# A change to a kernel

A Trainium2 kernel in raw Bass for eight cores. Each change is traced through the code before it is run; then its result is given, and at the end why.

## The inputs

From the reference program:

~~~python
D_MODEL = 1024
BATCH = 8
SEQ = 2048
DEPTH = 1
DEC_BATCH = 128
DEC_SEQ = 1
MIX_WIDTH = 2 * D_MODEL
CONV_CH = MIX_WIDTH // 2
CONV_GROUPS = 16
SHORT_CONV_W = 3
SSM_CH = MIX_WIDTH - CONV_CH
SSM_HEAD_DIM = 64
SSM_HEADS = SSM_CH // SSM_HEAD_DIM
SSM_GROUPS = 2
SSM_STATE = 128
SSM_CONV_W = 4
SSM_CHUNK = 128
XBC_CH = SSM_CH + 2 * SSM_GROUPS * SSM_STATE
IN_COLS = 3 * CONV_CH + SSM_CH + XBC_CH + SSM_HEADS
D_FF = 4 * D_MODEL
ALPHA = (2 * DEPTH) ** 0.25
BETA = (8 * DEPTH) ** -0.25
LN_EPS = 1e-5
RMS_EPS = 1e-5
def setup_inputs(seed: int = 0) -> dict:
    key = jax.random.key(seed)
    ks = jax.random.split(key, 32)
    f32 = jnp.float32
    nrm = lambda k, shape, s: jax.random.normal(k, shape, f32) * s
    dt0 = jnp.exp(jax.random.uniform(ks[20], (DEPTH, SSM_HEADS), f32, np.log(1e-3), np.log(1e-1)))
    return {
        'x_prompt': nrm(ks[0], (BATCH, SEQ, D_MODEL), 1.0),
        'x_sample': nrm(ks[1], (DEC_BATCH, DEC_SEQ, D_MODEL), 1.0),
        'state_conv': nrm(ks[2], (DEPTH, DEC_BATCH, SHORT_CONV_W - 1, CONV_CH), 1.0),
        'state_ssm_conv': nrm(ks[3], (DEPTH, DEC_BATCH, SSM_CONV_W - 1, XBC_CH), 1.0),
        'state_ssm': nrm(ks[4], (DEPTH, DEC_BATCH, SSM_HEADS, SSM_HEAD_DIM, SSM_STATE), 0.1),
        'c_prompt': nrm(ks[5], (BATCH, D_MODEL), 1.0),
        'c_sample': nrm(ks[6], (DEC_BATCH, D_MODEL), 1.0),
        'w_ada': nrm(ks[7], (DEPTH, D_MODEL, 6 * D_MODEL), 0.1 * D_MODEL ** -0.5),
        'b_ada': nrm(ks[8], (DEPTH, 6 * D_MODEL), 0.01),
        'w_in': nrm(ks[9], (DEPTH, D_MODEL, IN_COLS), D_MODEL ** -0.5),
        'conv_w': nrm(ks[10], (DEPTH, SHORT_CONV_W, CONV_CH), SHORT_CONV_W ** -0.5),
        'conv_norm_w': 1.0 + nrm(ks[11], (DEPTH, CONV_CH), 0.02),
        'ssm_conv_w': nrm(ks[12], (DEPTH, SSM_CONV_W, XBC_CH), SSM_CONV_W ** -0.5),
        'ssm_conv_b': nrm(ks[13], (DEPTH, XBC_CH), 0.01),
        'dt_bias': dt0 + jnp.log(-jnp.expm1(-dt0)),
        'a_log': jnp.log(jax.random.uniform(ks[14], (DEPTH, SSM_HEADS), f32, 1.0, 16.0)),
        'd_skip': 1.0 + nrm(ks[15], (DEPTH, SSM_HEADS), 0.02),
        'ssm_norm_w': 1.0 + nrm(ks[16], (DEPTH, SSM_CH), 0.02),
        'w_out': nrm(ks[17], (DEPTH, MIX_WIDTH, D_MODEL), BETA * MIX_WIDTH ** -0.5),
        'ln1_g': 1.0 + nrm(ks[18], (DEPTH, D_MODEL), 0.02),
        'ln1_b': nrm(ks[19], (DEPTH, D_MODEL), 0.01),
        'w_up': nrm(ks[21], (DEPTH, D_MODEL, D_FF), D_MODEL ** -0.5),
        'w_down': nrm(ks[22], (DEPTH, D_FF, D_MODEL), BETA * D_FF ** -0.5),
        'ln2_g': 1.0 + nrm(ks[23], (DEPTH, D_MODEL), 0.02),
        'ln2_b': nrm(ks[24], (DEPTH, D_MODEL), 0.01),
    }
~~~

## The kernel

This version passes the check below. Parts that the changes do not touch are left out, as marked.

~~~python
import numpy as np
from contextlib import ExitStack
import concourse.bass as bass
import concourse.mybir as mybir
from concourse.bass_utils import run_bass_kernel_spmd
F32 = mybir.dt.float32
BF16 = mybir.dt.bfloat16
AF = mybir.ActivationFunctionType
ALU = mybir.AluOpType
AX = mybir.AxisListType
T = 2048
NS = 16
NTOK = T + NS
# ... lines 14 to 16 left out
NSLOT = 5
TILES = [(0, 512), (512, 512), (1024, 512), (1536, 512), (2048, 16)]
ORDER1 = [(0, 512), (512, 512), (1024, 512), (2048, 16), (1536, 512)]
ORDER2 = [(2048, 16), (0, 512), (512, 512), (1024, 512), (1536, 256), (1792, 256)]
V_BADA, V_CW, V_CNW, V_SCW, V_SCB = 0, 48, 72, 80, 128
V_L1G, V_L1B, V_L2G, V_L2B = 140, 148, 156, 164
V_DCH, V_ALCH, V_DTBCH, V_SNWCH = 172, 180, 188, 196
V_ALB, V_DTB, V_DSB = 204, 220, 236
NV = 252
C_ID, C_MLE, C_MGT, C_BONES, C_ONES, C_SEL = 0, 128, 256, 384, 512, 640
NC_ = 656
MASKED = -1e30
def bc(ap, shape):
    return ap.broadcast_to(shape)
def mm(pe, out, pairs):
    last = None
    for i, (l, m) in enumerate(pairs):
        last = pe.matmul(out, lhsT=l, rhs=m, start=(i == 0), stop=(i == len(pairs) - 1))
    return last
def heads(ap):
    return ap.rearrange("p (h x) -> p h x", x=64)
def build_program():
    nc = bass.Bass("TRN2", target_bir_lowering=False)
    din = lambda n, sh: nc.dram_tensor(n, sh, F32, kind="ExternalInput").ap()
    dout = lambda n, sh: nc.dram_tensor(n, sh, F32, kind="ExternalOutput").ap()
    xT_d = din("xT", [4, 128, 4096])
    xsT_d = din("xsT", [1024, NS])
    cT_d = din("cT", [1024, 17])
# ... lines 45 to 51 stand in the diff
    yT_d = dout("yT", [4, 128, 4096])
    ysT_d = dout("ysT", [1024, NS])
    ncp_d = dout("ncp", [128, 16])
    nscp_d = dout("nscp", [128, 36])
    nsp_d = dout("nsp", [128, 1024])
    ncs_d = dout("ncs", [128, 8 * NS * 2])
    nscs_d = dout("nscs", [128, 12 * NS * 3])
    nss_d = dout("nss", [NS, 128, 1024])
    with ExitStack() as es:
        sem = lambda n: es.enter_context(nc.semaphore(n))
        sb = lambda n, sh, dt=F32: es.enter_context(nc.sbuf_tensor("s_" + n, sh, dt))
        R1 = sb("R1", [128, 16 * NTOK], BF16)
# ... lines 64 to 66 left out
        vecs = sb("vecs", [128, NV])
        cst = sb("cst", [128, NC_])
        mod = sb("mod", [128, 48, 17])
        cTf = sb("cTf", [128, 8, 17])
        cTb = sb("cTb", [128, 8, 17], BF16)
        xs = sb("xs", [128, 8, NS])
        identb = sb("identb", [128, 128], BF16)
        bonesb = sb("bonesb", [128, 128], BF16)
        onesb = sb("onesb", [128, 128], BF16)
        DI = sb("DI", [128, 8, 128], BF16)
        maskb = sb("maskb", [128, 4, 128], BF16)
        dtb = sb("dtb", [128, 5, 256])
        zsS = sb("zsS", [128, 8, NS])
        aneg = sb("aneg", [128, 16])
        anegch = sb("anegch", [128, 8])
        wdt = sb("wdt", [128, 8, 16], BF16)
# ... lines 83 to 85 left out
        nscp_sb = sb("nscp_sb", [128, 12, 3])
        stc = sb("stc", [128, 8, NS, 2])
        stsc = sb("stsc", [128, 12, NS, 3])
        ncs_sb = sb("ncs_sb", [128, 8, NS, 2])
        nscs_sb = sb("nscs_sb", [128, 12, NS, 3])
# ... lines 91 to 98 stand in the diff
        R1f = R1.bitcast(F32)
        Ub32 = U.bitcast(F32)
        r2f = lambda off, n: R2[:, off:off + n]
        r2b = lambda off, n: R2b[:, 2 * off:2 * off + n]
        ident = cst[:, C_ID:C_ID + 128]
        mle = cst[:, C_MLE:C_MLE + 128]
        mgt = cst[:, C_MGT:C_MGT + 128]
        ones = cst[:, C_ONES:C_ONES + 128]
        blocks = []
# ... lines 108 to 122 stand in the diff
        for cb, h in ((1, 1), (2, 0), (2, 1), (3, 0), (3, 1)):
            B_OUT[cb, h] = addblk(D_OUT + 2 * cb + h)
        B_UP, B_DN = [], []
        for q in range(4):
            B_UP.append([addblk(D_MLP + 8 * q + i) for i in range(4)])
            B_DN.append([addblk(D_MLP + 8 * q + 4 + i) for i in range(4)])
        late_before = [8 + sum(LATE_ADA[:n]) for n in range(7)]
        late_end = [8] + [B_XBC[n + 1] for n in range(5)]
        d_vecs, d_cst, d_cT, d_xs, d_stc, d_stsc, d_wdt = (sem("d_" + n) for n in ("vecs", "cst", "cT", "xs", "stc", "stsc", "wdt"))
        d_w = [sem(f"d_w{i}") for i in range(NSLOT)]
        d_xin = [sem(f"d_xin{i}") for i in range(4)]
        d_st = [sem(f"d_st{i}") for i in range(4)]
        d_nss = [sem(f"d_nss{i}") for i in range(4)]
        d_out = sem("d_out")
        d_wo = [sem(f"d_wo{i}") for i in range(3)]
# ... lines 138 to 145 stand in the diff
        a_xt, a_btok, a_E, a_L, a_sbf, a_th, a_sq, a_rs = (sem(n) for n in ("a_xt", "a_btok", "a_E", "a_L", "a_sbf", "a_th", "a_sq", "a_rs"))
        v_xd, v_m, v_sadd, v_z, v_gate, v_fin, v_s0 = (sem(n) for n in ("v_xd", "v_m", "v_sadd", "v_z", "v_gate", "v_fin", "v_s0"))
        l_xw, l_ce, l_dec = sem("l_xw"), sem("l_ce"), sem("l_dec")
        sm_dve, sm_act, p_sT, v_rj, p_bcj, l_sd, v_st, p_zs, zs_ok, p_sn = (sem(n) for n in ("sm_dve", "sm_act", "p_sT", "v_rj", "p_bcj", "l_sd", "v_st", "p_zs", "zs_ok", "p_sn"))
        p_g, p_h, p_b, p_q, a_gcs, a_cB, a_sqc, a_rsc, v_pf, v_cA, v_gb, v_ymc, v_cz, l_ncp, l_ncs = (
            sem(n) for n in ("p_g", "p_h", "p_b", "p_q", "a_gcs", "a_cB", "a_sqc", "a_rsc", "v_pf", "v_cA", "v_gb", "v_ymc", "v_cz", "l_ncp", "l_ncs"))
        mm_o, v_xs, v_dns = (sem(n) for n in ("mm_o", "v_xs", "v_dns"))
        LN = [dict((n, sem(f"{n}{j}")) for n in ("v_x", "a_lsq", "p_mean", "p_msq", "v_stat", "a_rstd", "v_ln", "l_ln", "a_ln", "v_sv")) for j in range(2)]
        mm_up, a_rl, v_h, mm_dn, v_res = sem("mm_up"), sem("a_rl"), sem("v_h"), sem("mm_dn"), sem("v_res")
# ... lines 155 to 162 stand in the diff
        Btok = [R1[:, 5120 + i * 256:5376 + i * 256] for i in range(2)]
        A3 = R1[:, 5632:6400].rearrange("p (c x) -> p c x", x=48)
        acs3 = R1[0:48, 6400:8448]
        sqp = R1[:, 8448:10496].rearrange("p (k t) -> p k t", t=256)
        Lq = [R1f[:, 5248 + i * 512:5760 + i * 512].rearrange("p (h s) -> p h s", s=128) for i in range(2)]
        Eq = [R1f[:, 6272 + i * 512:6784 + i * 512].rearrange("p (h s) -> p h s", s=128) for i in range(2)]
        th = R1f[:, 7296:7808].rearrange("p (k t) -> p k t", t=256)
        zs = [r2f(4096 + i * 2048, 2048).rearrange("p (k t) -> p k t", t=256) for i in range(2)]
        sel = r2b(8192, 2048)[0:48, :].rearrange("p (h s) -> p h s", s=128)
        nsel = r2b(9216, 2048)[0:48, :].rearrange("p (h s) -> p h s", s=128)
        Mh = [r2b(10240 + i * 1024, 2048).rearrange("p (h s) -> p h s", s=128) for i in range(2)]
        CE = [r2b(12288 + i * 1024, 2048).rearrange("p (h s) -> p h s", s=128) for i in range(2)]
# ... lines 175 to 181 stand in the diff
        sqs = r2b(1024, 128).rearrange("p (k j) -> p k j", j=NS)
        BCtok = r2f(1088, 512)
        rhsj = [r2f(1600 + i * 512, 512) for i in range(2)]
        T1s = r2f(2624, 1024)
        Stb = [r2f(3648 + i * 1024, 1024).rearrange("p (k n) -> p k n", n=128) for i in range(4)]
        pful = [r2f(i * 2052, 2050) for i in range(2)]
        gcs = [r2f(4104 + i * 512, 512) for i in range(2)]
        cA = [r2f(5128 + i * 512, 512) for i in range(3)]
        cB = [r2f(6664 + i * 512, 512) for i in range(2)]
        gbcv = [r2f(7688 + i * 512, 512) for i in range(3)]
        sqb = [r2b(9224 + i * 256, 512) for i in range(3)]
        rsq = [r2f(9992 + i * 512, 512) for i in range(2)]
# ... lines 194 to 204 left out
        Vv = R1[:, 0:8 * NTOK].rearrange("p (k t) -> p k t", t=NTOK)
        HQ = R1[:, 8 * NTOK:16 * NTOK].rearrange("p (k t) -> p k t", t=NTOK)
        ysTr = ysT_d.rearrange("(k p) t -> p k t", p=128)
        iters = [(kb, cc, i) for kb in range(4) for cc in range(2) for i in range(5)]
        NI = len(iters)
        taps_before = [sum(2 if i < 4 else 3 for (_, _, i) in iters[:s]) for s in range(NI + 1)]
        full_before = [sum(1 for (_, _, i) in iters[:s] if i < 4) for s in range(NI + 1)]
        used_up = {}
# ... lines 213 to 221 stand in the diff
            for b, s in zip(B_CONV[kb], (p_g, p_h, p_b)):
                used_up[b] = (s, 10 * (kb + 1))
        for (cb, h), b in B_OUT.items():
            used_up[b] = (mm_o, 32 + 2 * (cb + 1))
        for q in range(4):
            for n in range(4):
                used_up[B_UP[q][n]] = (mm_up, 40 * q + 10 * (n + 1))
                used_up[B_DN[q][n]] = (mm_dn, 40 * q + 10 * (n + 1))
# ... lines 230 to 241 left out
        loaded = lambda b: (d_w[b % NSLOT], 16 * (b // NSLOT + 1))
        wslot = lambda b: ring[b % NSLOT]
        col = lambda b, kk, cc: wslot(b)[:, kk, cc * 128:(cc + 1) * 128]
        def load_blocks(pool, b0, b1):
            for b in range(b0, b1):
                if b >= NSLOT:
                    pool.wait_ge(*used_up[b - NSLOT])
                pool.dma_start(out=wslot(b)[:, :, :], in_=blocks[b]).then_inc(d_w[b % NSLOT], 16)
        def pe_program(pe):
            def modulation(blk0, blk1):
                for c in range(2 * blk0, 2 * blk1):
# ... lines 253 to 259 stand in the diff
            modulation(0, 8)
            for kx in range(12):
# ... lines 262 to 311 stand in the diff
                for j in range(4):
                    last = pe.matmul(pb[2][:, j * 128:(j + 1) * 128], lhsT=sel[:, 4 * q + j, :], rhs=acs3[:, c * 128:(c + 1) * 128], start=True, stop=True)
                last.then_inc(p_row, 1)
            def segs(c, q):
                if 4 * c + q >= 1:
                    pe.wait_ge(a_L, 4 * c + q)
                pe.matmul(pb[3][:, :], lhsT=identb[:], rhs=maskb[:], start=True, stop=False)
                pe.matmul(pb[3][:, :], lhsT=acs3[:, c * 128:(c + 1) * 128], rhs=nsel[:, 4 * q:4 * q + 4, :], start=False, stop=False)
                for j in range(4):
                    last = pe.matmul(pb[3][:, j * 128:(j + 1) * 128], lhsT=sel[:, 4 * q + j, :], rhs=acs3[:, c * 128:(c + 1) * 128], start=False, stop=(j == 3))
                last.then_inc(p_seg, 1)
            def gate_proj(c, u):
# ... lines 324 to 330 left out
                for cc in range(2):
                    last = mm(pe, pb[7][:, cc * 256:(cc + 1) * 256], [(col(B_Z[ku], kk, cc), Uv[:, kk, (c // 2) * 256:(c // 2 + 1) * 256]) for kk in range(8)])
# ... lines 333 to 338 left out
            def out_heads(m, g):
# ... lines 340 to 344 left out
                for kx in range(4 * g, 4 * g + 4):
                    cs = slice((kx % 4) * 128, (kx % 4 + 1) * 128)
                    pe.matmul(pb[4 + g][:, cs], lhsT=DI[:, kx, :], rhs=ymix[:, 8 + kx, m * 128:(m + 1) * 128], start=True, stop=False)
                    for h2 in range(2):
                        h = 2 * kx + h2
                        hs, ps = slice(h * 64, (h + 1) * 64), slice(h2 * 64, (h2 + 1) * 64)
                        pe.matmul(pb[4 + g][ps, cs], lhsT=xdt[m % 2][:, hs], rhs=Mh[m % 2][:, h, :], start=False, stop=False)
                        last = pe.matmul(pb[4 + g][ps, cs], lhsT=Sbf[:, hs], rhs=CE[m % 2][:, h, :], start=False, stop=True)
                last.then_inc(p_y, 1)
            for c in range(18):
                m = c - 1
                if c < 16:
# ... lines 357 to 359 left out
                    for kx in range(8):
                        last = pe.transpose(out=pbb[0][:, kx * 128:(kx + 1) * 128], in_=ymix[:, 8 + kx, ts_], identity=identb[:])
# ... lines 362 to 364 left out
                    for g in range(2):
                        last = pe.transpose(out=pbb[1][:, 512 + g * 128:512 + (g + 1) * 128], in_=BCT[:, g, ts_], identity=identb[:])
# ... lines 367 to 369 left out
                    for g in range(2):
                        last = pe.matmul(pb[1][:, g * 128:(g + 1) * 128], lhsT=BCT[:, g, ts_], rhs=BCT[:, 2 + g, ts_], start=True, stop=True)
# ... lines 372 to 381 left out
                if c >= 3 and c % 2 == 1:
# ... lines 383 to 386 left out
                    for g in range(2):
                        last = mm(pe, pb[7][:, g * 256:(g + 1) * 256], [(onesb[:], sqp[:, 4 * g + kk, :]) for kk in range(4)])
# ... lines 389 to 393 left out
                if c == 16:
                    pe.wait_ge(v_z, 32)
                    for k in range(8):
                        last = mm(pe, pb[7][:, k * 16:(k + 1) * 16], [(col(B_Z[k // 2], kk, k % 2), Uv[:, kk, T:NTOK]) for kk in range(8)])
                    last.then_inc(p_zs, 1)
                if 1 <= c <= 16:
                    state(m, 1)
                    out_heads(m, 1)
# ... lines 402 to 408 stand in the diff
            last.then_inc(p_sT, 1)
            for j in range(NS):
                pe.wait_ge(v_rj, j + 1)
                if j >= 7:
                    pe.wait_ge(v_st, 4 * (j - 7) + 3)
                mm(pe, pb[1 + j % 7][:, :], [(ones[0:16, :], rhsj[j % 2][0:16, :])]).then_inc(p_bcj, 1)
            pe.wait_ge(sm_act, 7)
            pe.wait_ge(v_st, 4 * NS)
            for g in range(2):
                last = mm(pe, pb[1][:, g * 16:(g + 1) * 16], [(onesb[:], sqs[:, 4 * g + kk, :]) for kk in range(4)])
            last.then_inc(p_sn, 1)
# ... lines 420 to 501 left out
        def act_program(act):
            A = lambda out, in_, func=AF.Copy, **kw: act.activation(out=out, in_=in_, func=func, **kw)
            act.wait_ge(d_cT, 16)
            A(cTb[:], cTf[:]).then_inc(c_act, 1)
            act.wait_ge(d_cst, 16)
            A(identb[:], ident).then_inc(c_act, 1)
            A(bonesb[:], cst[:, C_BONES:C_BONES + 128]).then_inc(c_act, 1)
            A(onesb[:], ones).then_inc(c_act, 1)
            act.wait_ge(d_vecs, 16)
            A(aneg[:], vecs[:, V_ALB:V_ALB + 16], AF.Exp).then_inc(c_act, 1)
            A(anegch[:], vecs[:, V_ALCH:V_ALCH + 8], AF.Exp).then_inc(c_act, 1)
            act.wait_ge(modv, 2)
            for i in range(4):
# ... lines 515 to 564 stand in the diff
                if Q >= 2:
                    act.wait_ge(l_ce, Q - 1)
                A(Eq[q % 2], pb[2][:, :].rearrange("p (h s) -> p h s", s=128), AF.Exp).then_inc(a_E, 1)
            def exp_segs(c, q):
# ... lines 569 to 572 left out
                A(Lq[q % 2], pb[3][:, :].rearrange("p (h s) -> p h s", s=128), AF.Exp).then_inc(a_L, 1)
# ... lines 574 to 719 left out
            def ln2_out(p, kk):
                t0, n = ORDER2[p]
                act.wait_ge(LN[1]["l_ln"], 8 * p + kk + 1)
                A(X1(kk, t0, n), lt1[(8 * p + kk) % 4][:, 0:n], AF.Identity, scale=vecs[:, V_L2G + kk:V_L2G + kk + 1],
                  bias=vecs[:, V_L2B + kk:V_L2B + kk + 1]).then_inc(LN[1]["a_ln"], 1)
# ... lines 725 to 734 left out
        def dve_program(dve):
            def tt(out, in0, in1, op):
                return dve.tensor_tensor(out=out, in0=in0, in1=in1, op=op)
            def ts(out, in0, s1, s2=None, op0=ALU.mult, op1=None):
                if op1 is None:
                    return dve.tensor_scalar(out=out, in0=in0, scalar1=s1, scalar2=None, op0=op0)
                return dve.tensor_scalar(out=out, in0=in0, scalar1=s1, scalar2=s2, op0=op0, op1=op1)
            def stt(out, in0, s, in1, op0=ALU.mult, op1=ALU.add):
                return dve.scalar_tensor_tensor(out=out, in0=in0, scalar=s, in1=in1, op0=op0, op1=op1)
            dve.wait_ge(d_cst, 16)
            dve.wait_ge(d_vecs, 16)
            for kx in range(8):
                last = ts(DI[:, kx, :], ident, vecs[:, V_DCH + kx:V_DCH + kx + 1])
            last.then_inc(c_dve, 1)
            ts(maskb[:], bc(cst[:, C_MGT:C_MGT + 128].unsqueeze(1), [128, 4, 128]), MASKED).then_inc(c_dve, 1)
# ... lines 750 to 759 stand in the diff
            dve.wait_ge(modv, 2)
            for i in range(4):
                dve.wait_ge(d_xin[i], 16)
                for kk in range(1, 8, 2):
                    ts(Uv[:, kk, i * 512:(i + 1) * 512], xin[i][:, kk, :], mod[:, 8 + kk, 0:1], mod[:, kk, 0:1], ALU.mult, ALU.add).then_inc(u_dve, 1)
                if i == 0:
                    dve.wait_ge(d_xs, 16)
# ... lines 767 to 798 stand in the diff
            ts(mod[:, 32:40, :], mod[:, 32:40, :], 1.0, op0=ALU.add).then_inc(modv, 1)
            ts(mod[:, 16:24, :], mod[:, 16:24, :], 1.0, 1.0 / ALPHA, op0=ALU.add, op1=ALU.mult).then_inc(modv, 1)
            ts(mod[:, 40:48, :], mod[:, 40:48, :], 1.0, 1.0 / ALPHA, op0=ALU.add, op1=ALU.mult).then_inc(modv, 1)
            dve.wait_ge(modv, 7)
            tt(A2[:], vecs[:, V_L1G:V_L1G + 8], mod[:, 32:40, 0], ALU.mult).then_inc(modv, 1)
# ... lines 804 to 839 stand in the diff
                for kx in range(kx0, kx0 + 4):
                    stt(ymix[:, 8 + kx, P * 256:(P + 1) * 256], zs[P % 2][:, kx, :], vecs[:, V_SNWCH + kx:V_SNWCH + kx + 1], rstdp[:, kx // 4, :],
                        ALU.mult, ALU.mult).then_inc(v_fin, 1)
            def gate_silu(c, u):
# ... lines 844 to 848 left out
                stt(zs[(c // 2) % 2][:, 2 * ku:2 * ku + 2, :], th, 1.0, pb[7][:, :].rearrange("p (k t) -> p k t", t=256), ALU.add, ALU.mult).then_inc(v_z, 1)
# ... lines 850 to 1082 left out
            dve.wait_ge(LN[1]["v_stat"], 24)
            for kk in range(8):
                ln_scale(LN[1], 5, kk, ORDER2, freed2)
        def pool_program(pool):
            load_blocks(pool, 0, 5)
# ... lines 1088 to 1101 stand in the diff
            pool.wait_ge(ac_dve, 3)
            for c in range(17):
                m = c - 1
                if c >= 1:
                    if m >= 1:
                        pool.wait_ge(a_sbf, 2 * m)
                    pool.tensor_tensor(out=heads(Sst), in0=heads(Sst), in1=bc(dec[:, m * 16:(m + 1) * 16].unsqueeze(2), [128, 16, 64]), op=ALU.mult).then_inc(l_dec, 1)
                if c < 16:
# ... lines 1110 to 1112 left out
                    pool.tensor_tensor(out=heads(xdtw[c % 2]), in0=heads(xTb), in1=bc(wst[:, c * 16:(c + 1) * 16].unsqueeze(2), [128, 16, 64]), op=ALU.mult).then_inc(l_xw, 1)
# ... lines 1114 to 1152 left out
        def sp_program(sp):
            k3 = lambda ap: ap.rearrange("(k p) c -> p k c", p=128)
            tile_kt = lambda d, i: d[i].rearrange("p (k t) -> p k t", t=512)
            sp.dma_start(out=vecs[:], in_=vecs_d).then_inc(d_vecs, 16)
            sp.dma_start(out=cst[:], in_=cst_d).then_inc(d_cst, 16)
            sp.dma_start(out=cTf[:], in_=k3(cT_d)).then_inc(d_cT, 16)
            sp.dma_start(out=xs[:], in_=k3(xsT_d)).then_inc(d_xs, 16)
            sp.dma_start(out=stc[:].rearrange("p a b c -> p (a b c)"), in_=stc_d).then_inc(d_stc, 16)
            sp.dma_start(out=stsc[:].rearrange("p a b c -> p (a b c)"), in_=stsc_d).then_inc(d_stsc, 16)
            for i in range(4):
# ... lines 1163 to 1170 stand in the diff
            sp.dma_start(out=nsp_d, in_=Sst).then_inc(d_out, 16)
            sp.wait_ge(d_out, 48)
            sp.wait_ge(v_fin, 64)
            sp.wait_ge(p_y, 32)
            for j in range(NS):
                if j >= 4:
                    sp.wait_ge(v_st, 4 * (j - 4) + 4)
                    sp.wait_ge(d_nss[j % 4], 16 * (j // 4))
                sp.dma_start(out=Stb[j % 4], in_=sts_d[j].rearrange("p (k n) -> p k n", n=128)).then_inc(d_st[j % 4], 16)
            sp.wait_ge(l_ncp, 8)
            sp.wait_ge(l_ncs, 8)
# ... lines 1182 to 1209 left out
def _blocks(w):
    n = w.shape[1] // 256
    return w.reshape(8, 128, n, 256).transpose(2, 1, 0, 3).reshape(n, 128, 2048)
_CACHE = {}
def kernel(x_prompt, x_sample, state_conv, state_ssm_conv, state_ssm, c_prompt, c_sample,
# ... lines 1215 to 1219 left out
    w_ada, w_in, w_out, w_up, w_down = f(w_ada)[0], f(w_in)[0], f(w_out)[0], f(w_up)[0], f(w_down)[0]
# ... lines 1221 to 1223 left out
    vecs = np.zeros((128, NV), np.float32)
    vecs[:, V_BADA:V_BADA + 48] = _fm(b_ada, 48)
    for tap in range(3):
        vecs[:, V_CW + tap * 8:V_CW + tap * 8 + 8] = _fm(conv_w[tap], 8)
    vecs[:, V_CNW:V_CNW + 8] = _fm(conv_norm_w, 8)
    for tap in range(4):
# ... lines 1230 to 1240 left out
    vecs[:, V_DTB:V_DTB + 16] = dt_bias[None, :]
    vecs[:, V_DSB:V_DSB + 16] = d_skip[None, :]
    consts = np.zeros((128, NC_), np.float32)
    idx = np.arange(128)
    consts[:, C_ID:C_ID + 128] = np.eye(128, dtype=np.float32)
    consts[:, C_MLE:C_MLE + 128] = (idx[:, None] <= idx[None, :])
    consts[:, C_MGT:C_MGT + 128] = (idx[:, None] > idx[None, :])
    consts[:, C_BONES:C_BONES + 128] = ((idx[:, None] // 64) == (idx[None, :] // 64))
    consts[:, C_ONES:C_ONES + 128] = 1.0
# ... lines 1250 to 1256 stand in the diff
        seq += [up_b[q * 4:q * 4 + 4], dn_b[q]]
    wblk = np.ascontiguousarray(np.concatenate(seq, axis=0))
    wdt = np.ascontiguousarray(w_in[:, 5632:5648].reshape(8, 128, 16).transpose(1, 0, 2).reshape(128, 128))
    tiles = lambda xT: np.ascontiguousarray(xT.reshape(8, 128, 4, 512).transpose(2, 1, 0, 3).reshape(4, 128, 4096))
    in_maps = []
    for b in range(8):
        js = slice(16 * b, 16 * b + 16)
        stc = state_conv[0, js]
        stsc = state_ssm_conv[0, js]
        in_maps.append({
            "xT": tiles(x_prompt[b].T),
# ... lines 1268 to 1289 left out
~~~

## The check

Each version is built for the chip and then run in the instruction-level simulator with its race detector on. The run must end, and the outputs must be finite and agree with the reference within bounds. A version can fail by a data race, a semaphore race, a deadlock, NaN or inf, wrong values, a read of memory that it has not written, or a refusal by the build. The simulator fills memory that was never written with NaN and refuses most reads of bytes that still belong to an earlier tile.

## Change 1, to the kernel above

~~~diff
--- before.py
+++ after.py
@@ -45,7 +45,7 @@
     stc_d = din("stc", [128, 8 * NS * 2])
     stsc_d = din("stsc", [128, 12 * NS * 3])
     sts_d = din("sts", [NS, 128, 1024])
-    wblk_d = din("wblk", [90, 128, 2048])
+    wblk_d = din("wblk", [86, 128, 2048])
     wdt_d = din("wdt", [128, 128])
     vecs_d = din("vecs", [128, NV])
     cst_d = din("consts", [128, NC_])
@@ -91,8 +91,10 @@
         xcs = sb("xcs", [128, 12, NS])
         dts = sb("dts", [128, 8, NS])
         small = sb("small", [128, 64])
-        pb = [es.enter_context(nc.psum_tensor(f"pb{i}", [128, 512], F32)) for i in range(8)]
-        pbb = [p.bitcast(BF16) for p in pb]
+        psum = es.enter_context(nc.psum_tensor("pb", [128, 4096], F32))
+        psumb = psum.bitcast(BF16)
+        pb = [psum[:, i * 512:(i + 1) * 512] for i in range(8)]
+        pbb = [psumb[:, i * 1024:(i + 1) * 1024] for i in range(8)]
         ymix = R1[:, :].rearrange("p (k t) -> p k t", t=NTOK)
         Uv = U[:, :].rearrange("p (k t) -> p k t", t=NTOK)
         R2b = R2.bitcast(BF16)
@@ -108,15 +110,14 @@
         def addblk(d):
             blocks.append(wblk_d[d].rearrange("p (k c) -> p k c", c=256))
             return len(blocks) - 1
-        D_ADA, D_XBC, D_DTX, D_Z, D_CONV, D_OUT, D_MLP = 0, 24, 30, 34, 38, 50, 58
-        LATE_ADA = [3, 3, 3, 3, 2, 2]
+        D_ADA, D_XBC, D_Z, D_CONV, D_OUT, D_MLP = 0, 24, 30, 34, 46, 54
+        LATE_ADA = [0, 0, 4, 4, 4, 4]
         B_ADA = [addblk(D_ADA + c) for c in range(8)]
         B_XBC = []
         for n in range(6):
             B_XBC.append(addblk(D_XBC + n))
             for _ in range(LATE_ADA[n]):
                 B_ADA.append(addblk(D_ADA + len(B_ADA)))
-        B_DTX = [addblk(D_DTX + c) for c in range(4)]
         B_Z = [addblk(D_Z + c) for c in range(4)]
         B_CONV = [[addblk(D_CONV + 3 * kb + g) for g in range(3)] for kb in range(4)]
         B_OUT = {}
@@ -138,8 +139,8 @@
         d_x = [sem(f"d_x{i}") for i in range(7)]
         c_act, c_dve = sem("c_act"), sem("c_dve")
         mm_ada, modv, u_act, u_dve, us_ok = sem("mm_ada"), sem("modv"), sem("u_act"), sem("u_dve"), sem("us_ok")
-        mm_x, pre_z, pre_ok, c0_ok, tap, silu, xsc, cs_ok, xcs_ok, pl_x, mm_dt, dts_ok = (
-            sem(n) for n in ("mm_x", "pre_z", "pre_ok", "c0_ok", "tap", "silu", "xsc", "cs_ok", "xcs_ok", "pl_x", "mm_dt", "dts_ok"))
+        mm_x, mm_xs, ac0, a_tail, tap, halo, silu, xsc, cs_ok, xcs_ok, l_ns, mm_dt, dts_ok = (
+            sem(n) for n in ("mm_x", "mm_xs", "ac0", "a_tail", "tap", "halo", "silu", "xsc", "cs_ok", "xcs_ok", "l_ns", "mm_dt", "dts_ok"))
         p_dt, sp_dve, sp_act, p_cum, ac_act, ac_dve, v_a3, p_a3, a_a3 = (
             sem(n) for n in ("p_dt", "sp_dve", "sp_act", "p_cum", "ac_act", "ac_dve", "v_a3", "p_a3", "a_a3"))
         p_xT, p_bT, p_cb, p_row, p_seg, p_y, p_st, p_z, p_ss = (sem(n) for n in ("p_xT", "p_bT", "p_cb", "p_row", "p_seg", "p_y", "p_st", "p_z", "p_ss"))
@@ -155,8 +156,12 @@
         xin = [x.rearrange("p (k t) -> p k t", t=512) for x in (R1f[:, 0:4096], R1f[:, 4096:8192], r2f(12320, 4096), R1f[:, 12352:16448])]
         ustmp = xcs[:, 0:8, :]
         BCT = r2b(0, 4 * T).rearrange("p (k t) -> p k t", t=T)
-        pre = [r2f(4096 + i * 2064, 2051) for i in range(2)]
-        ctmp = [[r2f(8224 + (i * 2 + j) * 512, 512) for j in range(2)] for i in range(4)]
+        xps = [psum[:, i * 1024:(i + 1) * 1024] for i in range(3)]
+        xac = [r2f(4096 + i * 1024, 1024) for i in range(3)]
+        cs1, cs2 = (r2f(7680 + i * 192, 192).rearrange("p (k j) -> p k j", j=NS) for i in range(2))
+        E16 = r2f(10240, 1024)[0:16, :].rearrange("p (h x) -> p h x", x=64)
+        dtr = r2f(11264, 16)[0:16, :]
+        late_ada = lambda c: pb[6][:, (c - 16) * 17:(c - 15) * 17] if c < 46 else pb[7][:, 192 + (c - 46) * 17:209 + (c - 46) * 17]
         xdt = [R1[:, i * 1024:(i + 1) * 1024] for i in range(2)]
         xTb = R1[:, 2048:3072]
         xdtw = [R1[:, 3072 + i * 1024:4096 + i * 1024] for i in range(2)]
@@ -175,7 +180,7 @@
         Sst, Sbf = r2f(14336, 1024), r2b(15360, 1024)
         rstdp = r2f(15872, 512).rearrange("p (g t) -> p g t", t=256)
         dtall, dta, acs, dec, wst = (dtb[:, i, :] for i in range(5))
-        spt = [r2f(4096 + i * 256, 256) for i in range(2)]
+        spt = [r2f(7168 + i * 256, 256) for i in range(2)]
         ch3 = lambda off: r2f(off, 128).rearrange("p (k j) -> p k j", j=NS)
         dtch, dAch, xdts, ysm, gs = (ch3(i * 128) for i in range(5))
         t1s, t2s = r2f(768, 128), r2f(896, 128)
@@ -213,9 +218,7 @@
         for n, b in enumerate(B_ADA):
             used_up[b] = (mm_ada, n + 1)
         for n, b in enumerate(B_XBC):
-            used_up[b] = (mm_x, 10 * (n + 1))
-        for n, b in enumerate(B_DTX):
-            used_up[b] = (mm_dt, n + 1)
+            used_up[b] = (mm_xs, 2 * (n + 1))
         for n, b in enumerate(B_Z):
             used_up[b] = (p_zs, 1)
         for kb in range(4):
@@ -253,7 +256,8 @@
                     b, cc = B_ADA[c // 2], c % 2
                     if cc == 0:
                         pe.wait_ge(*loaded(b))
-                    last = mm(pe, pb[5 + c // 16][:, (c % 16) * 32:(c % 16) * 32 + 17], [(col(b, kk, cc), cTb[:, kk, :]) for kk in range(8)])
+                    out = pb[5][:, c * 32:c * 32 + 17] if c < 16 else late_ada(c)
+                    last = mm(pe, out, [(col(b, kk, cc), cTb[:, kk, :]) for kk in range(8)])
                     if cc == 1:
                         last.then_inc(mm_ada, 1)
             pe.wait_ge(c_act, 1)
@@ -262,50 +266,50 @@
                 b, cc = B_XBC[kx // 2], kx % 2
                 if cc == 0:
                     pe.wait_ge(*loaded(b))
-                for i, (t0, n) in enumerate(TILES):
-                    g = kx * 5 + i
-                    if kx == 0:
-                        if i < 4:
+                for h in range(2):
+                    hh = 2 * kx + h
+                    if hh >= 3:
+                        pe.wait_ge(tap, 3 * (hh - 2))
+                        pe.wait_ge(a_tail, hh - 2)
+                    for i in (2 * h, 2 * h + 1):
+                        if kx == 0:
                             pe.wait_ge(u_act, 4 * (i + 1))
                             pe.wait_ge(u_dve, 4 * (i + 1))
-                        else:
-                            pe.wait_ge(us_ok, 2)
-                    if g >= 5:
-                        ko, io = divmod(g - 5, 5)
-                        if io < 4:
-                            pe.wait_ge(tap, 3 * (ko * 4 + io) + 3)
-                        else:
-                            pe.wait_ge(xsc, ko + 1)
-                    mm(pe, pb[g % 5][:, 0:n], [(col(b, kk, cc), Uv[:, kk, t0:t0 + n]) for kk in range(8)]).then_inc(mm_x, 1)
-                if cc == 1:
+                        last = mm(pe, xps[hh % 3][:, (i % 2) * 512:(i % 2 + 1) * 512], [(col(b, kk, cc), Uv[:, kk, i * 512:(i + 1) * 512]) for kk in range(8)])
+                    last.then_inc(mm_x, 1)
+                if kx == 0:
+                    pe.wait_ge(us_ok, 2)
+                mm(pe, pb[7][:, kx * 16:(kx + 1) * 16], [(col(b, kk, cc), Uv[:, kk, T:NTOK]) for kk in range(8)]).then_inc(mm_xs, 1)
+                if kx == 0:
+                    pe.wait_ge(d_wdt, 16)
+                    for c in range(16):
+                        mm(pe, pb[6][:, c * 16:(c + 1) * 16], [(Uv[:, kk, c * 128:(c + 1) * 128], wdt[:, kk, :]) for kk in range(8)])
+                    mm(pe, pb[6][0:16, 256:272], [(wdt[:, kk, :], Uv[:, kk, T:NTOK]) for kk in range(8)]).then_inc(p_dt, 1)
+                if kx == 2:
+                    pe.wait_ge(ac_dve, 1)
+                    pe.wait_ge(dts_ok, 1)
+                    mm(pe, pb[6][:, 0:256], [(mle, dta)]).then_inc(p_cum, 1)
+                    mm(pe, pb[6][:, 256:512], [(ones, dta)]).then_inc(p_cum, 1)
+                if kx in (5, 6):
+                    n = kx - 5
+                    pe.wait_ge(v_a3, 5)
+                    if n == 1:
+                        pe.wait_ge(a_a3, 1)
+                    for c in range(8):
+                        last = pe.transpose(out=pbb[6][0:48, c * 128:(c + 1) * 128], in_=A3[:, n * 8 + c, :], identity=identb[:])
+                    last.then_inc(p_a3, 1)
+                if kx == 4:
+                    for k in range(8):
+                        last = pe.matmul(pb[7][:, 256 + k * 16:272 + k * 16], lhsT=E16[:, 2 * k:2 * k + 2, :], rhs=dtr, start=True, stop=True)
+                    last.then_inc(mm_dt, 1)
+                if cc == 1 and late_before[kx // 2 + 1] > late_before[kx // 2]:
+                    pe.wait_ge(a_a3, 2)
                     modulation(late_before[kx // 2], late_before[kx // 2 + 1])
-            pe.wait_ge(tap, 144)
-            pe.wait_ge(xsc, 12)
+            pe.wait_ge(ac_dve, 3)
+            pe.wait_ge(silu, 24)
+            pe.wait_ge(a_tail, 24)
+            pe.wait_ge(v_s0, 4)
             pe.wait_ge(modv, 4)
-            for k in range(8):
-                b, cc = B_DTX[k // 2], k % 2
-                if cc == 0:
-                    pe.wait_ge(*loaded(b))
-                last = mm(pe, pb[4][:, k * 16:(k + 1) * 16], [(col(b, kk, cc), Uv[:, kk, T:NTOK]) for kk in range(8)])
-                if cc == 1:
-                    last.then_inc(mm_dt, 1)
-            pe.wait_ge(d_wdt, 16)
-            for c in range(16):
-                last = mm(pe, pb[5][:, c * 16:(c + 1) * 16], [(Uv[:, kk, c * 128:(c + 1) * 128], wdt[:, kk, :]) for kk in range(8)])
-            last.then_inc(p_dt, 1)
-            pe.wait_ge(ac_dve, 1)
-            mm(pe, pb[6][:, 0:256], [(mle, dta)]).then_inc(p_cum, 1)
-            mm(pe, pb[7][:, 0:256], [(ones, dta)]).then_inc(p_cum, 1)
-            pe.wait_ge(v_a3, 5)
-            pe.wait_ge(dts_ok, 1)
-            for n in range(2):
-                for c in range(8):
-                    last = pe.transpose(out=pbb[3 + n][0:48, c * 128:(c + 1) * 128], in_=A3[:, n * 8 + c, :], identity=identb[:])
-                last.then_inc(p_a3, 1)
-            pe.wait_ge(ac_dve, 3)
-            pe.wait_ge(silu, 48)
-            pe.wait_ge(v_s0, 4)
-            pe.wait_ge(a_a3, 2)
             def rows(c, q):
                 if 4 * c + q >= 1:
                     pe.wait_ge(a_E, 4 * c + q)
@@ -402,7 +406,7 @@
                 if c < 16:
                     rows(c, 3)
                     segs(c, 3)
-            pe.wait_ge(xcs_ok, 12)
+            pe.wait_ge(xcs_ok, 1)
             pe.wait_ge(v_fin, 64)
             for k in range(4):
                 last = pe.transpose(out=pb[0][0:16, k * 128:(k + 1) * 128], in_=xcs[:, 8 + k, :], identity=ident)
@@ -515,50 +519,50 @@
                 act.wait_ge(d_xin[i], 16)
                 for kk in range(0, 8, 2):
                     A(Uv[:, kk, i * 512:(i + 1) * 512], xin[i][:, kk, :], AF.Identity, scale=mod[:, 8 + kk, 0:1], bias=mod[:, kk, 0:1]).then_inc(u_act, 1)
-            act.wait_ge(us_ok, 2)
-            act.wait_ge(pre_z, 2)
-            act.wait_ge(u_act, 16)
-            act.wait_ge(u_dve, 16)
-            silu_out = lambda m: ymix[:, 8 + m // 4, (m % 4) * 512:(m % 4 + 1) * 512] if m < 32 else BCT[:, m // 4 - 8, (m % 4) * 512:(m % 4 + 1) * 512]
-            def silu_of(m):
-                act.wait_ge(tap, 3 * m + 3)
-                A(silu_out(m), ctmp[m % 4][1], AF.Silu, bias=vecs[:, V_SCB + m // 4:V_SCB + m // 4 + 1]).then_inc(silu, 1)
-            for kx in range(12):
-                prb = pre[kx % 2]
-                for i in range(4):
-                    m, t0 = kx * 4 + i, i * 512
-                    act.wait_ge(mm_x, kx * 5 + i + 1)
-                    if kx >= 2:
-                        act.wait_ge(tap, 3 * ((kx - 2) * 4 + min(i + 1, 3)) + 3)
-                        act.wait_ge(pl_x, kx - 1)
-                    A(prb[:, 3 + t0:515 + t0], pb[i][:, :]).then_inc(pre_ok, 1)
-                    act.wait_ge(pre_ok, m + 1)
-                    if m >= 4:
-                        act.wait_ge(tap, 3 * (m - 4) + 3)
-                    A(ctmp[m % 4][0], prb[:, t0:t0 + 512], AF.Identity, scale=vecs[:, V_SCW + kx:V_SCW + kx + 1]).then_inc(c0_ok, 1)
-                    if i > 0:
-                        silu_of(m - 1)
-                silu_of(kx * 4 + 3)
-                act.wait_ge(mm_x, kx * 5 + 5)
-                A(nscs_sb[:, kx, :, 2], pb[4][:, 0:16]).then_inc(xsc, 1)
-                act.wait_ge(cs_ok, 4 * (kx + 1))
-                A(xcs[:, kx, :], small[:, 0:16], AF.Silu, bias=vecs[:, V_SCB + kx:V_SCB + kx + 1]).then_inc(xcs_ok, 1)
-            act.wait_ge(mm_dt, 4)
-            A(dts[:].rearrange("p a b -> p (a b)"), pb[4][:, 0:128]).then_inc(dts_ok, 1)
-            act.wait_ge(sp_dve, 1)
-            A(spt[1], spt[0], AF.Abs).then_inc(sp_act, 1)
-            act.wait_ge(sp_act, 1)
-            A(spt[1], spt[1], AF.Exp, scale=-1.0).then_inc(sp_act, 1)
-            act.wait_ge(sp_act, 2)
-            A(spt[1], spt[1], AF.Ln, bias=1.0).then_inc(sp_act, 1)
-            act.wait_ge(p_cum, 2)
-            A(acs, pb[6][:, 0:256]).then_inc(ac_act, 1)
-            A(dec, pb[7][:, 0:256], AF.Exp).then_inc(ac_act, 1)
-            act.wait_ge(ac_dve, 2)
-            A(wst, wst, AF.Exp, scale=-1.0).then_inc(ac_act, 1)
-            for n in range(2):
-                act.wait_ge(p_a3, n + 1)
-                A(acs3[:, n * 1024:(n + 1) * 1024], pbb[3 + n][0:48, 0:1024]).then_inc(a_a3, 1)
+            def silu_of(hh):
+                kx, h = divmod(hh, 2)
+                act.wait_ge(tap, 3 * hh + 3)
+                if h == 1:
+                    act.wait_ge(halo, 3 * kx + 3)
+                out = ymix[:, 8 + kx, h * 1024:(h + 1) * 1024] if kx < 8 else BCT[:, kx - 8, h * 1024:(h + 1) * 1024]
+                A(out, xac[hh % 3], AF.Silu, bias=vecs[:, V_SCB + kx:V_SCB + kx + 1]).then_inc(silu, 1)
+            for hh in range(24):
+                kx, h = divmod(hh, 2)
+                act.wait_ge(mm_x, hh + 1)
+                if hh >= 3:
+                    act.wait_ge(silu, hh - 2)
+                A(xac[hh % 3], xps[hh % 3], AF.Copy, scale=vecs[:, V_SCW + 36 + kx:V_SCW + 37 + kx]).then_inc(ac0, 1)
+                if h == 0 and kx >= 2:
+                    act.wait_ge(halo, 3 * (kx - 1))
+                A(small[:, (kx % 2) * 4:(kx % 2) * 4 + 3] if h == 0 else nscp_sb[:, kx, :], xps[hh % 3][:, 1021:1024]).then_inc(a_tail, 1)
+                if hh >= 1:
+                    silu_of(hh - 1)
+                if hh == 4:
+                    act.wait_ge(sp_dve, 1)
+                    A(spt[1], spt[0], AF.Abs).then_inc(sp_act, 1)
+                    act.wait_ge(sp_act, 1)
+                    A(spt[1], spt[1], AF.Exp, scale=-1.0).then_inc(sp_act, 1)
+                    act.wait_ge(sp_act, 2)
+                    A(spt[1], spt[1], AF.Ln, bias=1.0).then_inc(sp_act, 1)
+                if hh == 7:
+                    act.wait_ge(p_cum, 2)
+                    A(acs, pb[6][:, 0:256]).then_inc(ac_act, 1)
+                    A(dec, pb[6][:, 256:512], AF.Exp).then_inc(ac_act, 1)
+                if hh == 10:
+                    act.wait_ge(ac_dve, 2)
+                    A(wst, wst, AF.Exp, scale=-1.0).then_inc(ac_act, 1)
+                if hh in (13, 15):
+                    n = (hh - 13) // 2
+                    act.wait_ge(p_a3, n + 1)
+                    A(acs3[:, n * 1024:(n + 1) * 1024], pbb[6][0:48, 0:1024]).then_inc(a_a3, 1)
+            silu_of(23)
+            act.wait_ge(mm_xs, 12)
+            act.wait_ge(mm_ada, 24)
+            A(nscs_sb[:, :, :, 2], pb[7][:, 0:192].rearrange("p (k j) -> p k j", j=NS)).then_inc(xsc, 1)
+            act.wait_ge(mm_dt, 1)
+            A(dts[:].rearrange("p a b -> p (a b)"), pb[7][:, 256:384]).then_inc(dts_ok, 1)
+            act.wait_ge(cs_ok, 8)
+            A(xcs[:], cs1, AF.Silu).then_inc(xcs_ok, 1)
             def exp_rows(c, q):
                 Q = 4 * c + q
                 act.wait_ge(p_row, Q + 1)
@@ -750,10 +754,26 @@
             dve.wait_ge(c_act, 6)
             ts(aneg[:], aneg[:], -1.0).then_inc(c_dve, 1)
             ts(anegch[:], anegch[:], -1.0).then_inc(c_dve, 1)
+            for out, sign in ((sel, 1.0), (nsel, -1.0)):
+                ts(out, bc(cst[0:48, C_SEL:C_SEL + 16].unsqueeze(2), [48, 16, 128]), sign).then_inc(v_s0, 1)
+            ts(E16, bc(cst[0:16, C_ID:C_ID + 16].unsqueeze(2), [16, 16, 64]), 1.0).then_inc(c_dve, 1)
+            wb = lambda k: bc(vecs[:, V_SCW + k * 12:V_SCW + k * 12 + 12].unsqueeze(2), [128, 12, NS])
+            dve.wait_ge(d_stsc, 16)
+            tt(cs1, stsc[:, :, :, 0], wb(0), ALU.mult).then_inc(cs_ok, 1)
+            for k in (1, 2):
+                if k == 2:
+                    dve.wait_ge(cs_ok, 3)
+                tt(cs2, stsc[:, :, :, k], wb(k), ALU.mult).then_inc(cs_ok, 1)
+                dve.wait_ge(cs_ok, 2 * k)
+                tt(cs1, cs1, cs2, ALU.add).then_inc(cs_ok, 1)
+            dve.wait_ge(cs_ok, 5)
+            tt(cs1, cs1, bc(vecs[:, V_SCB:V_SCB + 12].unsqueeze(2), [128, 12, NS]), ALU.add).then_inc(cs_ok, 1)
             def mod_bias(grp):
-                dve.wait_ge(mm_ada, 8 * (grp + 1))
-                tt(mod[:, grp * 16:(grp + 1) * 16, :], pb[5 + grp][:, :].rearrange("p (c x) -> p c x", x=32)[:, :, 0:17],
-                   bc(vecs[:, V_BADA + grp * 16:V_BADA + (grp + 1) * 16].unsqueeze(2), [128, 16, 17]), ALU.add).then_inc(modv, 1)
+                dve.wait_ge(mm_ada, (8, 24, 24)[grp])
+                c0, c1 = (0, 16, 46, 48)[grp:grp + 2]
+                src = (pb[5][:, :].rearrange("p (c x) -> p c x", x=32)[:, :, 0:17], pb[6][:, 0:510].rearrange("p (c x) -> p c x", x=17),
+                       pb[7][:, 192:226].rearrange("p (c x) -> p c x", x=17))[grp]
+                tt(mod[:, c0:c1, :], src, bc(vecs[:, V_BADA + c0:V_BADA + c1].unsqueeze(2), [128, c1 - c0, 17]), ALU.add).then_inc(modv, 1)
             mod_bias(0)
             dve.wait_ge(modv, 1)
             ts(mod[:, 8:16, :], mod[:, 8:16, :], 1.0, op0=ALU.add).then_inc(modv, 1)
@@ -767,32 +787,55 @@
                     tt(ustmp, xs[:], mod[:, 8:16, 1:17], ALU.mult).then_inc(us_ok, 1)
                     dve.wait_ge(us_ok, 1)
                     tt(Uv[:, :, T:NTOK], ustmp, mod[:, 0:8, 1:17], ALU.add).then_inc(us_ok, 1)
-            for i in range(2):
-                dve.memset(pre[i][:, 0:3], 0.0).then_inc(pre_z, 1)
-            dve.wait_ge(d_stsc, 16)
-            for kx in range(12):
+            d3 = lambda ap: ap.rearrange("p (c h) -> p c h", h=16)
+            for hh in range(24):
+                kx, h = divmod(hh, 2)
                 w = lambda k: vecs[:, V_SCW + k * 12 + kx:V_SCW + k * 12 + kx + 1]
-                prb = pre[kx % 2]
-                for i in range(4):
-                    m, t0 = kx * 4 + i, i * 512
-                    c0, c1 = ctmp[m % 4]
-                    dve.wait_ge(c0_ok, m + 1)
-                    if m >= 4:
-                        dve.wait_ge(silu, m - 3)
-                    stt(c1, prb[:, t0 + 1:t0 + 513], w(1), c0).then_inc(tap, 1)
-                    dve.wait_ge(tap, 3 * m + 1)
-                    stt(c0, prb[:, t0 + 2:t0 + 514], w(2), c1).then_inc(tap, 1)
-                    dve.wait_ge(tap, 3 * m + 2)
-                    stt(c1, pb[i][:, :], w(3), c0).then_inc(tap, 1)
-                cs = small[:, 0:16]
-                if kx >= 1:
-                    dve.wait_ge(xcs_ok, kx)
-                ts(cs, stsc[:, kx, :, 0], w(0)).then_inc(cs_ok, 1)
-                for k in range(1, 4):
-                    dve.wait_ge(cs_ok, 4 * kx + k)
-                    if k == 3:
-                        dve.wait_ge(xsc, kx + 1)
-                    stt(cs, stsc[:, kx, :, k] if k < 3 else nscs_sb[:, kx, :, 2], w(k), cs).then_inc(cs_ok, 1)
+                ac, ps = xac[hh % 3], xps[hh % 3]
+                dve.wait_ge(ac0, hh + 1)
+                for d in (1, 2, 3):
+                    if d > 1:
+                        dve.wait_ge(tap, 3 * hh + d - 1)
+                    stt(ac[:, d:1024], ps[:, 0:1024 - d], w(3 - d), ac[:, d:1024]).then_inc(tap, 1)
+                if h == 1:
+                    tail = small[:, (kx % 2) * 4:(kx % 2) * 4 + 3]
+                    dve.wait_ge(a_tail, hh)
+                    for d in (1, 2, 3):
+                        dve.wait_ge(*(tap, 3 * hh + 3) if d == 1 else (halo, 3 * kx + d - 1))
+                        stt(ac[:, 0:d], tail[:, 3 - d:3], w(3 - d), ac[:, 0:d]).then_inc(halo, 1)
+                if hh == 2:
+                    dve.wait_ge(p_dt, 1)
+                    tt(d3(spt[0]), d3(pb[6][:, 0:256]), bc(vecs[:, V_DTB:V_DTB + 16].unsqueeze(1), [128, 16, 16]), ALU.add).then_inc(sp_dve, 1)
+                    dve.tensor_copy(out=dtr, in_=pb[6][0:16, 256:272]).then_inc(dts_ok, 1)
+                if hh == 4:
+                    dve.wait_ge(sp_act, 3)
+                    ts(spt[0], spt[0], 0.0, op0=ALU.max).then_inc(sp_dve, 1)
+                    dve.wait_ge(sp_dve, 2)
+                    tt(dtall, spt[0], spt[1], ALU.add).then_inc(sp_dve, 1)
+                    dve.wait_ge(sp_dve, 3)
+                    dve.wait_ge(c_dve, 5)
+                    tt(d3(dta), d3(dtall), bc(aneg[:, :].unsqueeze(1), [128, 16, 16]), ALU.mult).then_inc(ac_dve, 1)
+                if hh == 8:
+                    dve.wait_ge(ac_act, 2)
+                    tt(wst, acs, pb[6][:, 256:512], ALU.subtract).then_inc(ac_dve, 1)
+                    r1, r2 = d3(spt[0]), d3(spt[1])
+                    dve.tensor_copy(out=A3[:, :, 0:16], in_=d3(acs)).then_inc(v_a3, 1)
+                    dve.wait_ge(v_a3, 1)
+                    tt(r1, d3(acs), A3[:, :, 0:16], ALU.subtract).then_inc(v_a3, 1)
+                    dve.wait_ge(v_a3, 2)
+                    dve.tensor_copy(out=A3[:, :, 16:32], in_=r1).then_inc(v_a3, 1)
+                    dve.wait_ge(v_a3, 3)
+                    tt(r2, r1, A3[:, :, 16:32], ALU.subtract).then_inc(v_a3, 1)
+                    dve.wait_ge(v_a3, 4)
+                    dve.tensor_copy(out=A3[:, :, 32:48], in_=r2).then_inc(v_a3, 1)
+                if hh == 11:
+                    dve.wait_ge(ac_act, 3)
+                    tt(wst, wst, dtall, ALU.mult).then_inc(ac_dve, 1)
+            dve.wait_ge(xsc, 1)
+            tt(cs2, nscs_sb[:, :, :, 2], wb(3), ALU.mult).then_inc(cs_ok, 1)
+            dve.wait_ge(cs_ok, 7)
+            tt(cs1, cs1, cs2, ALU.add).then_inc(cs_ok, 1)
+            dve.wait_ge(dts_ok, 2)
             mod_bias(1)
             mod_bias(2)
             dve.wait_ge(modv, 4)
@@ -804,36 +847,6 @@
             tt(B2[:], vecs[:, V_L1B:V_L1B + 8], mod[:, 32:40, 0], ALU.mult).then_inc(modv, 1)
             dve.wait_ge(modv, 9)
             tt(B2[:], B2[:], mod[:, 24:32, 0], ALU.add).then_inc(modv, 1)
-            d3 = lambda ap: ap.rearrange("p (c h) -> p c h", h=16)
-            dve.wait_ge(p_dt, 1)
-            dve.wait_ge(silu, 48)
-            tt(d3(spt[0]), d3(pb[5][:, 0:256]), bc(vecs[:, V_DTB:V_DTB + 16].unsqueeze(1), [128, 16, 16]), ALU.add).then_inc(sp_dve, 1)
-            dve.wait_ge(sp_act, 3)
-            ts(spt[0], spt[0], 0.0, op0=ALU.max).then_inc(sp_dve, 1)
-            dve.wait_ge(sp_dve, 2)
-            tt(dtall, spt[0], spt[1], ALU.add).then_inc(sp_dve, 1)
-            dve.wait_ge(pl_x, 12)
-            dve.memset(Sst, 0.0).then_inc(v_s0, 1)
-            dve.memset(Sbf, 0.0).then_inc(v_s0, 1)
-            for out, sign in ((sel, 1.0), (nsel, -1.0)):
-                ts(out, bc(cst[0:48, C_SEL:C_SEL + 16].unsqueeze(2), [48, 16, 128]), sign).then_inc(v_s0, 1)
-            dve.wait_ge(sp_dve, 3)
-            dve.wait_ge(c_dve, 4)
-            tt(d3(dta), d3(dtall), bc(aneg[:, :].unsqueeze(1), [128, 16, 16]), ALU.mult).then_inc(ac_dve, 1)
-            dve.wait_ge(ac_act, 2)
-            tt(wst, acs, pb[7][:, 0:256], ALU.subtract).then_inc(ac_dve, 1)
-            r1, r2 = d3(spt[0]), d3(spt[1])
-            dve.tensor_copy(out=A3[:, :, 0:16], in_=d3(acs)).then_inc(v_a3, 1)
-            dve.wait_ge(v_a3, 1)
-            tt(r1, d3(acs), A3[:, :, 0:16], ALU.subtract).then_inc(v_a3, 1)
-            dve.wait_ge(v_a3, 2)
-            dve.tensor_copy(out=A3[:, :, 16:32], in_=r1).then_inc(v_a3, 1)
-            dve.wait_ge(v_a3, 3)
-            tt(r2, r1, A3[:, :, 16:32], ALU.subtract).then_inc(v_a3, 1)
-            dve.wait_ge(v_a3, 4)
-            dve.tensor_copy(out=A3[:, :, 32:48], in_=r2).then_inc(v_a3, 1)
-            dve.wait_ge(ac_act, 3)
-            tt(wst, wst, dtall, ALU.mult).then_inc(ac_dve, 1)
             dve.wait_ge(ac_dve, 3)
             def finish(P, kx0):
                 dve.wait_ge(a_rs, 2 * P + 2)
@@ -1088,14 +1101,12 @@
             pool.dma_start(out=wdt[:], in_=wdt_d.rearrange("p (k c) -> p k c", c=16)).then_inc(d_wdt, 16)
             load_blocks(pool, 5, B_XBC[0] + 1)
             pool.wait_ge(d_stsc, 16)
+            pool.tensor_copy(out=nscs_sb[:, :, :, 0:2], in_=stsc[:, :, :, 1:3]).then_inc(l_ns, 1)
+            pool.wait_ge(u_act, 12)
+            pool.wait_ge(u_dve, 12)
+            pool.memset(Sst, 0.0).then_inc(v_s0, 1)
+            pool.memset(Sbf, 0.0).then_inc(v_s0, 1)
             nxt = B_XBC[0] + 1
-            for kx in range(12):
-                lim = (B_XBC[kx // 2] if kx % 2 else late_end[kx // 2]) + NSLOT
-                load_blocks(pool, nxt, lim)
-                nxt = lim
-                pool.tensor_copy(out=nscs_sb[:, kx, :, 0:2], in_=stsc[:, kx, :, 1:3])
-                pool.wait_ge(pre_ok, kx * 4 + 4)
-                pool.tensor_copy(out=nscp_sb[:, kx, :], in_=pre[kx % 2][:, T:T + 3]).then_inc(pl_x, 1)
             load_blocks(pool, nxt, B_Z[3] + 1)
             nxt = B_Z[3] + 1
             pool.wait_ge(v_s0, 4)
@@ -1163,8 +1174,9 @@
                 if i > 0:
                     sp.wait_ge(*loaded(B_ADA[2 + i]))
                 sp.dma_start(out=xin[i], in_=tile_kt(xT_d, i)).then_inc(d_xin[i], 16)
-            sp.wait_ge(pl_x, 12)
-            sp.wait_ge(xsc, 12)
+            sp.wait_ge(a_tail, 24)
+            sp.wait_ge(xsc, 1)
+            sp.wait_ge(l_ns, 1)
             sp.dma_start(out=nscp_d, in_=nscp_sb[:].rearrange("p a b -> p (a b)")).then_inc(d_out, 16)
             sp.dma_start(out=nscs_d, in_=nscs_sb[:].rearrange("p a b c -> p (a b c)")).then_inc(d_out, 16)
             sp.wait_ge(v_sadd, 32)
@@ -1250,7 +1262,7 @@
     consts[0:48, C_SEL:C_SEL + 16] = np.tile(np.eye(16, dtype=np.float32), (3, 1))
     in_b, out_b = _blocks(w_in[:, 0:5632]), [_blocks(w_out[h * 1024:(h + 1) * 1024]) for h in range(2)]
     up_b, dn_b = _blocks(w_up), [_blocks(w_down[q * 1024:(q + 1) * 1024]) for q in range(4)]
-    seq = [_blocks(w_ada), in_b[16:22], _blocks(np.repeat(w_in[:, 5632:5648], 64, axis=1)), in_b[12:16]]
+    seq = [_blocks(w_ada), in_b[16:22], in_b[12:16]]
     seq += [in_b[g * 4 + kb][None] for kb in range(4) for g in (1, 2, 0)]
     seq += [out_b[h][cb][None] for cb in range(4) for h in range(2)]
     for q in range(4):
~~~

### Trace

1. Hunks in order.
- `wblk_d` goes from 90 to 86 blocks, and the host `seq` drops the repeated dt weights.
- PSUM becomes one tensor `psum` [128, 4096]; `pb[i]` and `pbb[i]` become views of it.
- `D_DTX`/`B_DTX` go, and `LATE_ADA = [0, 0, 4, 4, 4, 4]`.
- Semaphores: `pre_z, pre_ok, c0_ok, pl_x` go; `mm_xs, ac0, a_tail, halo, l_ns` arrive.
- R2 views: `xac`, `cs1`, `cs2`, `E16`, `dtr`; `spt` moves. `xps` are PSUM bank pairs 0-1, 2-3, 4-5. `late_ada` is in banks 6 and 7.
- `used_up` for XBC goes by `mm_xs`.
- PE: the x-projection loop works in half sequences, with dt, cumulative sums, A3 transposes and late modulation inside it.
- ACT: new 24-trip loop. DVE: taps straight from PSUM, with dt work inside the loop.
- Pool: state memsets and one state copy. SP: new waits.

2. Block counts. ADA 24, XBC 6, Z 4, CONV 12, OUT 8, MLP 32 sum to 86. The offsets 0, 24, 30, 34, 46, 54 match, and `seq` loses the same four blocks. This agrees.

3. R2 bytes, in fp32 columns. `xac` is 4096-7168, `spt` 7168-7680, `cs1`/`cs2` 7680-8064, `sel`/`nsel` 8192-10240, `E16` 10240-11264, `dtr` 11264-11280. `xin[2]` begins at 12320. Is `Sst` (14336 on) memset while `xin[2]` is still read? Pool waits `u_act, 12` and `u_dve, 12`, which end tile i=2. That closes it.

4. Bank reuse of `xps`. At hh = 3 PE waits `tap, 3` and `a_tail, 1`, which end hh = 0's reads of banks 0-1; at hh = 23 it waits 63 and 21, which end hh = 20. `xps[2]` includes bank 5, the first modulation's output. `mod_bias(0)` reads it before `modv` 2, and PE at kx = 0 waits on `u_act`, which follows `modv` 2. Ordered.

5. Tap arithmetic. The first copy uses column 36 + kx, tap 3. For d = 1, 2, 3 the shifted source has weight `w(3 - d)`. The halo adds `tail[:, 3-d:3]` to `ac[:, 0:d]`, so position 0 at d = 1 gets the last element of the previous half. Correct.

6. ACT's tail read and DVE's taps. ACT increments `ac0`, then reads `xps[hh % 3][:, 1021:1024]`; DVE waits only `ac0` and reads columns 0 to 1022 of the same bank pair. Nothing orders these two reads in the second bank. The Trainium skill's PSUM page says that reads by ScalarE and VectorE of one bank and quadrant collide when they meet. Whether the check counts a read against a read does not follow from the printed lines. This stays as a possible fault B.

7. Bank 6 early. kx = 0 writes dt at 0:256 and 256:272, with `p_dt` on the last. DVE at hh = 2 reads both, giving `sp_dve` 1 and `dts_ok` 1. ACT at hh = 4 gives `sp_act` 3, and DVE at hh = 4 then gives `ac_dve` 1. PE waits `ac_dve, 1` at kx = 2 after it has issued hh = 4 and 5, so `mm_x` is already 6. hh = 5 itself needs `tap` 9 and `a_tail` 3, from hh = 2, which are reachable. No cycle here.

8. `dts_ok` has two incrementers. ACT's increment waits `mm_dt`, issued by PE at kx = 4 after its own `dts_ok, 1` wait. The value 1 can only be DVE's, so the wait is unambiguous.

9. Cumulative sums. PE at kx = 2 writes both halves of bank 6. ACT at hh = 7 waits `p_cum, 2`, needing `mm_x` 8, the end of kx = 3. DVE at hh = 8 waits `ac_act, 2` and delivers `v_a3` 5; it needs `mm_x` 9, in kx = 4. PE waits for `v_a3, 5` at kx = 5 with `mm_x` at 12. Reachable.

10. The transposes and late modulation, by hand. `if kx in (5, 6)` sets n = 0 at kx = 5 and n = 1 at kx = 6, each with one `p_a3`. So `p_a3` reaches 1 at kx = 5 and 2 only at kx = 6.

`late_before = [8 + sum(LATE_ADA[:n]) for n in range(7)]` gives 8, 8, 8, 12, 16, 20, 24. The guard `cc == 1 and late_before[kx // 2 + 1] > late_before[kx // 2]` gives:
- kx = 1: 8 > 8, no.
- kx = 3: 8 > 8, no.
- kx = 5: `late_before[3]` = 12 against `late_before[2]` = 8, yes.

So at kx = 5, after issuing n = 0, PE executes `pe.wait_ge(a_a3, 2)`.

Who raises `a_a3`? Only ACT in `if hh in (13, 15)`: n = 0 at hh = 13, n = 1 at hh = 15 after `act.wait_ge(p_a3, 2)`. The second `p_a3` is behind the stopped PE, in kx = 6. Even the first is out of reach: ACT at hh = 12 waits `mm_x, 13`, and PE has issued only 12, since hh = 12 belongs to kx = 6. `a_a3` therefore stays 0 and PE never moves.

11. Could another source satisfy it? The printed code that raises `a_a3` in this phase is that one ACT line; the old two-trip copy loop is removed. The left-out parts are untouched by the change, and ACT cannot reach any later part because its queue stands at `mm_x, 13`. DVE stands at hh = 12 on `ac0, 13`. Pool cannot help: loading blocks raises `d_w` only. The cycle is closed on every schedule.

12. Does it stop earlier for another reason? Ring loads: XBC slots are released by `mm_xs`, raised after each kx, and ADA blocks 0-7 by `mm_ada`; the blocks through XBC2 load before kx = 5. Pool's first five loads need nothing. No earlier stall appears.

13. Operands. `E16[:, 2 * k:2 * k + 2, :]` is a contiguous [16, 2, 64] stationary operand, 128 columns, fp32 against fp32 `dtr`; the result repeats head dt over 64 channels, as the removed weights did. The builder's view of a three-dimensional `lhsT` is not shown. `AF.Copy` with a per-partition scale falls within what the ScalarE page describes.

14. Bank 7. Small projections occupy 0:192, late modulation 192:226, dt 256:384. ACT reads after `mm_xs, 12` and `mm_ada, 24`; DVE reads after `dts_ok, 2`. Sound if reached.

15. Weighing. The cycle in step 10 is certain: PE at kx = 5 waits for `a_a3` 2, whose transposes PE itself would issue at kx = 6. The read pair in step 6 is only possible as a reported fault, and the build question in step 13 has no supporting line. The forecast is a hang, with PE on `a_a3`, ACT on `mm_x` and DVE on `ac0`.

Verdict before the run: it deadlocks (chance of passing: 3 in 100).

### Result

The version failed with a data race.

~~~text
PsumBankConflict: PSUM bank conflict (core 0): DVE READ(pb) and the earlier Activation READ(pb) both use PSUM bank 1, partitions 0-31, and nothing orders them: the earlier instruction is Activation instruction #24 and engine DVE is only synchronized with Activation instructions through #23.
Prior Instruction I-9083 : ACT Activation out=[dt.float32@s_small_set:[[64, 128], [1, 3]]] in=[dt.float32@pb_set+1021:[[4096, 128], [1, 3]], 0, 1, 0] func=ActivationFunctionType.Copy  update:S[a_tail]++1
Current Instruction I-11673 : DVE TensorScalarPtr out=[dt.float32@s_R2_set+4097:[[16512, 128], [1, 1023]]] in=[dt.float32@pb_set:[[4096, 128], [1, 1023]], dt.float32@s_vecs_set+104:[[252, 128], [1, 1]], dt.float32@s_R2_set+4097:[[16512, 128], [1, 1023]]] op0=AluOpType.mult reverse0=False op1=AluOpType.add reverse1=False apply_transpose=False is_tensor_scalar_addr=False is_scalar_tensor_tensor=True is_tensor_tensor_scan=False negate_second_output=False  update:S[tap]++1
~~~

## Trying a fix

Step 6 found it: the Activation read at pb+1021 (`a_tail`, instruction #24) and DVE's first tap on columns 0 to 1022 share bank 1, and `ac0` covers only #23. DVE needs `a_tail` too. Step 10's wait for `a_a3` 2 at kx = 5 is mended as well.

~~~diff
--- before.py
+++ after.py
@@ -112,5 +112,5 @@
             return len(blocks) - 1
         D_ADA, D_XBC, D_Z, D_CONV, D_OUT, D_MLP = 0, 24, 30, 34, 46, 54
-        LATE_ADA = [0, 0, 4, 4, 4, 4]
+        LATE_ADA = [0, 0, 0, 4, 6, 6]
         B_ADA = [addblk(D_ADA + c) for c in range(8)]
         B_XBC = []
@@ -794,4 +794,5 @@
                 ac, ps = xac[hh % 3], xps[hh % 3]
                 dve.wait_ge(ac0, hh + 1)
+                dve.wait_ge(a_tail, hh + 1)
                 for d in (1, 2, 3):
                     if d > 1:
~~~

`a_tail` hh + 1 puts both ACT reads before the taps, and ACT's tail read needs only halos of earlier halves, so no cycle arises. `late_before` becomes 8, 8, 8, 8, 12, 18, 24: modulation first waits for `a_a3` 2 at kx = 7, when ACT can reach hh = 15. The total stays 24 and the ring order follows the list. The remaining risk is a fault in a later phase or a left-out consumer. Chance of passing: 83 in 100.

The patched version passed the check.

The run confirms that the two edits together pass the check; neither was tested alone, and the patched version was not run on a chip. The patch cures the race. It gives up the overlap of DVE's first tap with ACT's tail read and starts late modulation at kx = 7. The message counts DVE's order with Activation by instruction number, and the tail read comes right after the `ac0` copy. By that count the kept `ac0` wait adds nothing. "needs only halos" is too narrow: the tail read also queues behind `mm_x` and earlier `silu` waits.

## Why change 1 failed

A shared PSUM bank and partition quadrant needs an order between two engines even when both read; the message and the PSUM page agree on it. Before the change, ACT read each tapped bank once per trip, and `c0_ok` came after that read. The change adds a second ACT read, the tail, behind the one that raises `ac0`, and DVE's first tap waits for `ac0` alone.

A chip can be exposed: the page measures such ScalarE and VectorE reads as error 1004 with wrong data, if they overlap. Whether these two would meet was not tried.

The trace in hindsight. Step 6 found the exact pair and then left it as "a possible fault B", saying that whether a read counts against a read "does not follow from the printed lines". The PSUM page, which step 6 itself cites, says "reads against reads included". Step 15 then ranked it below the hang as only possible, though the order is missing on every schedule, from hh = 0 on, against kx = 5 for the hang. Step 12 asked whether anything stops earlier and looked only at stalls.

The hang of step 10 stands by the code, but the failing run was reported at the race, so no run shows the hang. The patched version does not have it: its first late modulation comes at kx = 7, after PE has issued the second transposes at kx = 6 and given `mm_x` 16, so ACT can reach hh = 15.

To carry over. When a change lets VectorE read PSUM directly beside ScalarE, check that every ScalarE access to that bank and quadrant is ordered before or after VectorE's read, not just the access that produced its operand. Read against read counts, and a fault at the first trip outranks a hang many trips later.
